# A change to a kernel

A Trainium2 kernel in raw Bass. Each change is traced through the code before it is run; then its result is given, and at the end why.

## The inputs

From the reference program:

~~~python
D_MODEL = 1024
BATCH = 1
SEQ = 512
DEPTH = 2
CTX_LEN = 256
GRID_W = 64
BLOCK = 128
WINDOW = 128
ROPE_BASE = 10000.0
EPS = 1e-6
N_MOD = 6
D_FF = 4 * D_MODEL
A_HEADS = 4
A_HEAD_DIM = D_MODEL // 8
A_WIDTH = A_HEADS * A_HEAD_DIM
A_GATES = 4 * A_HEADS
B_HEADS = 8
B_KV_HEADS = 2
B_HEAD_DIM = D_MODEL // 16
B_WIDTH = B_HEADS * B_HEAD_DIM
B_KV_WIDTH = B_KV_HEADS * B_HEAD_DIM
AB_IN = 4 * A_WIDTH + A_GATES + B_WIDTH + 2 * B_KV_WIDTH
AB_OUT = A_WIDTH + B_WIDTH
C_HEADS = 8
C_KV_HEADS = 2
C_HEAD_DIM = D_MODEL // 8
C_WIDTH = C_HEADS * C_HEAD_DIM
C_KV_WIDTH = C_KV_HEADS * C_HEAD_DIM
C_IN = C_WIDTH + 2 * C_KV_WIDTH
D_MIX = D_MODEL
HEAD_DIM = 64
A_WIDTH_2 = A_HEADS * HEAD_DIM
A_CHUNK = 128
B_DK = 64
B_DV = 64
B_WIDTH_2 = B_HEADS * B_DV
B_CONV = 4
B_CHUNK = 64
C_HEADS_2 = 4
C_DK = 32
C_DV = 64
C_KEY = C_HEADS_2 * C_DK
C_WIDTH_2 = C_HEADS_2 * C_DV
C_RANK = 16
C_TAU = 16.0
C_CHUNK = 64
D_FF_2 = 2816
ALPHA = (2.0 * DEPTH) ** 0.25
EPS_2 = 1e-5
def setup_inputs(seed=0):
    out = dict(first_inputs(seed))
    for name, value in second_inputs(seed + 1).items():
        if name != "x":
            out[name + "_2"] = value
    return out
def setup_inputs(seed=0):
    import zlib
    import numpy as np
    out = dict(_drawn_inputs(seed))
    spreads = {}
    factors = {'norm1_g': 3.129,
     'mlstm_norm_g': 8.0,
     'swa_q_norm_g': 8.0,
     'swa_k_norm_g': 8.0,
     'swa_sink': 8.0,
     'c_q_norm_g': 8.0,
     'c_k_norm_g': 8.0,
     'sgu_ln_g_2': 8.0,
     'sgu_ln_b_2': 57.543,
     'sgu_b_2': 3.502,
     'gdn_norm_g_2': 2.838,
     'gla_gate_b_2': 8.0,
     'gla_norm_g_2': 5.131}
    for name, (base, spread) in spreads.items():
        noise = np.random.default_rng([zlib.crc32(name.encode()), seed]).standard_normal(out[name].shape)
        drawn = base * np.exp(spread * noise) if base else spread * noise
        out[name] = __import__('jax').numpy.asarray(drawn.astype(out[name].dtype))
    for name, factor in factors.items():
        out[name] = (out[name] * factor).astype(out[name].dtype)
    return out
~~~

## The kernel

This version passes the check below. Parts that the changes do not touch are left out, as marked.

~~~python
from contextlib import ExitStack
import numpy as np
import concourse.bass as bass
from concourse import mybir
F32 = mybir.dt.float32
F32R = mybir.dt.float32r
ALU = mybir.AluOpType
ACT = mybir.ActivationFunctionType
AX = mybir.AxisListType.X
P = 128
D = 1024
KD = D // P
CTX = 256
SEQ = 512
TOK = CTX + SEQ
# ... lines 16 to 21 left out
ALPHA = 4.0 ** 0.25
NEG = -1e30
ALL = [(0, 384), (384, 768)]
LAT = [(256, 768)]
# ... lines 26 to 45 left out
    at, out = 0, {}
# ... lines 47 to 86 left out
def ftiles(w, cols, kt=KD):
# ... lines 88 to 102 left out
def ttiles(w, cols, kt=KD):
# ... lines 104 to 130 left out
class Signal:
    def __init__(self, sem):
        self.sem = sem
        self.seen = {}
    def at(self, who, k):
        return self.seen.get(who, 0) + k + 1
    def advance(self, who, n):
        self.seen[who] = self.seen.get(who, 0) + n
    def next(self, who, step=1):
        self.seen[who] = self.seen.get(who, 0) + step
        return self.seen[who]
class Out:
    def __init__(self, bank, ready, who, freed, reuse):
        self.bank, self.ready, self.who, self.freed, self.reuse = bank, ready, who, freed, reuse
class Banks:
    def __init__(self):
        self.n, self.done, self.user = 0, {"act": 0, "dve": 0}, [None] * 8
        self.first = 0
    def take(self, who):
        bank = self.first + self.n % (8 - self.first)
        self.n += 1
        self.done[who] += 1
        out = Out(bank, self.n, who, self.done[who], self.user[bank])
        self.user[bank] = (who, self.done[who])
        return out
def program(nc, xT_d, vec_d, shared_d, first_d, second_d, gup_d, sguw_d, sgub_d, crow_d, ada_d, w_d, out_d):
    with ExitStack() as ctx:
        def sb(name, cols):
            return ctx.enter_context(nc.sbuf_tensor(name, [P, cols], F32))
        def signal(name):
            return Signal(ctx.enter_context(nc.semaphore(name)))
# ... lines 162 to 165 left out
        XH = ctx.enter_context(nc.sbuf_tensor("XH", [P, 2 * KD, TOK], F32))
        X, H = XH[:, 0:KD, :], XH[:, KD:2 * KD, :]
        H_r = nc.alloc_sbuf_tensor_at("H_r", [P, KD, TOK], F32R, offset=nc.sbuf_base - KD * TOK * 4)
# ... lines 169 to 175 left out
        mods = ctx.enter_context(nc.sbuf_tensor("mods", [P, 2, 2, 48], F32))
        amul = ctx.enter_context(nc.sbuf_tensor("amul", [P, 2, 2, 2, 8], F32))
        cs = ctx.enter_context(nc.sbuf_tensor("cs", [P, 8, 2], F32))
        small = sb("small", 160)
        PS = ctx.enter_context(nc.psum_tensor("PS", [P, 8, 512], F32))
        def V(name, i=0, n=1):
            return vec[:, VOFF[name][0] + i:VOFF[name][0] + i + n]
        def C(name, i=0, n=P):
            if name in SHARED_AT:
                return con[:, SHARED_AT[name] + i:SHARED_AT[name] + i + n]
            at = FIRST_AT[name] if name in FIRST_AT else SECOND_AT[name]
            return con2[:, at + i:at + i + n]
        def area(at, *dims, of=arena):
            n = int(np.prod(dims))
            assert at + n <= ARENA, (at, n)
            a = of[:, at:at + n]
            if len(dims) == 2:
                return a.rearrange("p (a b) -> p a b", a=dims[0])
            if len(dims) == 3:
                return a.rearrange("p (a b c) -> p a b c", a=dims[0], b=dims[1])
            return a
# ... lines 197 to 206 left out
        evac = {"act": signal("evacuated_by_act"), "dve": signal("evacuated_by_dve")}
# ... lines 208 to 212 left out
        ada_done = signal("ada_products_ready")
        sq_ready = signal("squares_ready")
        sum_ready = signal("sums_ready")
        std_ready = signal("std_ready")
        norm_ready = signal("normed_ready")
        mean_used = signal("mean_used")
        affine_done = signal("norm_scaled")
# ... lines 220 to 226 stand in the diff
        def v_link(dve, ins):
            ins.then_inc(dve_step.sem, 1)
            dve.wait_ge(dve_step.sem, dve_step.next("dve"))
        def end_stage(eng, who):
            eng.drain().then_inc(stage.sem, 1)
            eng.wait_ge(stage.sem, stage.next(who, 3))
        class Weights:
# ... lines 234 to 255 left out
            at = RAW_SLABS
            order = []
            inputs = 0
        def split_up_to(dve, slab):
            while Splits.at < min(slab, N_SLABS):
                n = Splits.at
                dve.wait_ge(slab_loaded[n % RING].sem, 16 * (n // RING + 1))
# ... lines 263 to 295 stand in the diff
                    if o.reuse:
# ... lines 297 to 302 stand in the diff
                        w_hi, w_lo, last_of_slab = split_tiles(pe, t["n"])
                        for o, (lo, hi) in zip(t["outs"], t["segs"]):
                            x_hi, x_lo = t["rhs"](k, lo, hi)
                            for j, (w, x) in enumerate(((w_hi, x_hi), (w_hi, x_lo), (w_lo, x_hi))):
                                flags = dict(start=(k == 0 and j == 0), stop=(k == kt - 1 and j == 2))
                                if t["mode"] == "F":
                                    ins = pe.matmul(PS[:, o.bank, 0:hi - lo], w[:, 0, :], x, **flags)
                                else:
                                    ins = pe.matmul(PS[:, o.bank, 0:t["n"] * P], x, w.rearrange("p a b -> p (a b)"), **flags)
                            if k == kt - 1:
                                ins.then_inc(mm_done.sem, 1)
                        if last_of_slab:
                            if k == kt - 1:
# ... lines 316 to 324 stand in the diff
                t["last_slab"] = tiles[n - 1]["last_slab"]
            return tiles
        ada_loaded = [signal(f"ada_half_loaded{i}") for i in range(ADA_SLOTS)]
        ada_used = signal("ada_half_used")
        def ada_slot(n):
            return (rstd, mean, ada_extra)[n % ADA_SLOTS]
        def ada_fetch(act, n):
# ... lines 332 to 338 left out
        def ada_half(dve, n):
# ... lines 340 to 342 left out
            def summed(s, out):
                at = ada_col(l, m, s) + half
                return nc.vector.scalar_tensor_tensor(out=out, in0=w, scalar=1.0, in1=silu_rows[s][:, 512 * half:512 * half + 512],
                                                      op0=ALU.mult, op1=ALU.mult, accum_out=small[:, at:at + 1])
            if l == 0 or m < ADA_FIRST:
                v_link(dve, summed(1, scratch[:]))
            summed(0, w).then_inc(ada_used.sem, 1)
        def ada_close(dve, l, lo, hi):
            dve.wait_ge(ada_used.sem, 2 * ADA_LATER.index((l, hi - 1)) + 2)
            step = ada_col(l, lo + 1, 0) - ada_col(l, lo, 0)
            for s in range(step // 2):
                at, out = ada_col(l, lo, s), mods[:, l, s, lo:hi]
                parts = [small[:, at + f:at + f + step * (hi - lo - 1) + 1:step] for f in range(2)]
                v_link(dve, nc.vector.tensor_tensor(out, parts[0], parts[1], ALU.add))
                v_link(dve, nc.vector.tensor_tensor(out, out, V("ada_b", 48 * l + lo, hi - lo), ALU.add))
# ... lines 358 to 361 left out
        def gain(l, s, n):
            g = V("norm1_g" if n == 0 else "norm2_g", 8 * l, 8)
            return nc.vector.scalar_tensor_tensor(out=amul[:, l, s, n, :], in0=mods[:, l, s, 24 * n + 8:24 * n + 16],
                                                  scalar=1.0, in1=g, op0=ALU.add, op1=ALU.mult)
        def ada_over(tiles, halves, per):
            for i, n in enumerate(halves):
                tiles[i // per].setdefault("ada_load", []).append(n)
                tiles[i // per + 1].setdefault("ada_sum", []).append(n)
            return -(-len(halves) // per) + 1
        def gemm_evac(eng, who, tiles):
            for i, t in enumerate(tiles + [dict(late=None), dict(late=None)]):
                if who == "act" and i >= 2 and tiles[i - 2]["late"]:
                    tiles[i - 2]["late"](eng)
                if i >= len(tiles):
                    continue
# ... lines 377 to 383 stand in the diff
                    for n in t.get("ada_sum", []):
# ... lines 385 to 390 stand in the diff
                        width = hi - lo if t["mode"] == "F" else t["n"] * P
# ... lines 392 to 397 stand in the diff
        def planned(n):
            Planned.at += n
            return (Planned.at - 1) // SLAB
        def ftile(rhs, segs, who, ev, kt=KD, post=None, late=None):
            return dict(mode="F", n=1, kt=kt, segs=segs, rhs=rhs, ev=ev, post=post, late=late, outs=[banks.take(who) for _ in segs],
                        last_slab=planned(kt))
        def ttile(rhs, toks, n, who, ev):
            return dict(mode="T", n=n, kt=KD, segs=[(P * t, P * t + P) for t in toks], rhs=rhs, ev=ev, post=None, late=None,
                        outs=[banks.take(who) for _ in toks], last_slab=planned(KD * n))
        XHI = area(18464, KD, TOK, of=arena_r)
        XHI2 = area(20480, KD, SEQ, of=arena_r)
# ... lines 409 to 417 left out
        def split_tiles_of(src, second, segs):
            Fresh.need = []
            for k in range(KD):
# ... lines 421 to 423 left out
        def split_dve(src, second, segs):
            def fn(dve):
                for k in range(KD):
# ... lines 427 to 431 left out
        def copy_act(dst, scale=1.0):
            def ev(eng, ps, lo, hi):
                return nc.scalar.activation(dst(lo, hi), ps, ACT.Copy, scale=scale)
            return ev
        def func_act(dst, func):
            def ev(eng, ps, lo, hi):
                return nc.scalar.activation(dst(lo, hi), ps, func)
            return ev
        def copy_dve(dst):
            def ev(eng, ps, lo, hi):
                return nc.vector.tensor_copy(dst(lo, hi), ps)
            return ev
        def streams(lo, hi):
            return [(s, max(lo, a), min(hi, b)) for s, a, b in ((1, 0, CTX), (0, CTX, TOK)) if max(lo, a) < min(hi, b)]
        scratch = sb("scratch", 512)
        diags = scratch
        rstd = sb("rstd", 512)
        mean = sb("mean", 512)
        ada_extra = sb("ada_extra", 512)
        silu_ctx = sb("silu_ctx", D)
        silu_rows = (con2[:, FIRST_AT["cos128"]:FIRST_AT["cos128"] + D], silu_ctx[:])
        def root(i):
            return mean if i == 1 else rstd
# ... lines 455 to 460 stand in the diff
                nc.scalar.activation(r, r, ACT.Exp, scale=-0.5).then_inc(std_ready.sem, 1)
# ... lines 462 to 471 stand in the diff
            a_link(act, ins)
            for i in range(len(segs)):
                power(i)
            for k in range(KD):
                for lo, hi in segs:
                    act.wait_ge(norm_ready.sem, norm_ready.next("act"))
                    affine(act, k, lo, hi).then_inc(affine_done.sem, 1)
        def norm_pe(pe, segs):
            for i, (lo, hi) in enumerate(segs):
                for k in range(KD):
                    pe.wait_ge(sq_ready.sem, sq_ready.next("pe"))
# ... lines 483 to 493 stand in the diff
                high_part(xhi(centred, k, lo, hi), (X if centred else H)[:, k, lo:hi]).then_inc(xhi_ready.sem, 1)
                Splits.order.append(("input", Splits.inputs))
                Splits.inputs += 1
# ... lines 497 to 502 stand in the diff
                    high(parts[n - 2][0], *segs[parts[n - 2][1]])
            for k, i in parts[-2:]:
                high(k, *segs[i])
        tmp_sq = area(0, KD, TOK)
        def modulate(l, n):
            def affine(act, k, lo, hi):
                for s, a, b in streams(lo, hi):
                    ins = nc.scalar.activation(H[:, k, a:b], H[:, k, a:b], ACT.Identity,
                                               bias=mods[:, l, s, 24 * n + k:24 * n + k + 1], scale=amul[:, l, s, n, k:k + 1])
                return ins
            return affine
        def layer_norm_affine(name, l):
            def affine(act, k, lo, hi):
                return nc.scalar.activation(X[:, k, lo:hi], H[:, k, lo:hi], ACT.Identity, bias=V(name + "_b", 8 * l + k),
                                            scale=V(name + "_g", 8 * l + k))
# ... lines 518 to 521 left out
        def ada_act(act):
            act.dma_start(con[:], shared_d).then_inc(loaded.sem, 16)
            act.dma_start(con2[:, 0:FIRST_AT["cos128"]], first_d[:, 0:FIRST_AT["cos128"]]).then_inc(loaded.sem, 16)
            act.dma_start(X[:], xT_d.rearrange("(k p) t -> p k t", p=P)).then_inc(loaded.sem, 16)
# ... lines 526 to 528 left out
            nc.scalar.activation(cs[:, :, 0], V("c", 0, 8), ACT.Silu)
            nc.scalar.activation(cs[:, :, 1], V("c_ctx", 0, 8), ACT.Silu).then_inc(silu_c.sem, 1)
# ... lines 531 to 536 left out
        def ada_pe(pe):
            pe.wait_ge(silu_c.sem, 1)
            for i in range(N_ADA):
                for k in range(KD):
                    w, last_of_slab = raw_tiles(pe, 4)
                    ins = pe.matmul(PS[0:2, 2 + i, :], cs[:, k, :], w.rearrange("p a b -> p (a b)"), start=(k == 0), stop=(k == KD - 1))
                    if last_of_slab:
                        if k == KD - 1:
# ... lines 545 to 550 left out
            for m in range(ADA_FIRST):
                ins = pe.transpose(PS[:, 0, 2 * m:2 * m + 2], ada_rows[0:2, P * m:P * m + P], C("ident")[0:2, 0:2])
            ins.then_inc(ada_done.sem, 1)
        def ada_dve(dve):
# ... lines 555 to 557 left out
            for s in range(2):
                v_link(dve, nc.vector.tensor_tensor(mods[:, 0, s, 0:ADA_FIRST],
                                                    PS[:, 0, 0:2 * ADA_FIRST].rearrange("p (m s) -> p m s", s=2)[:, :, s],
                                                    V("ada_b", 0, ADA_FIRST), ALU.add))
# ... lines 562 to 565 left out
        def head_norm(items, at):
# ... lines 567 to 571 left out
            def act_fn(act):
                for g in range(0, len(items), per):
                    group = range(g, min(g + per, len(items)))
                    for i in group:
                        if i >= HSQ:
                            act.wait_ge(hn_sum.sem, hn_sum.at("act", i - HSQ))
                        nc.scalar.activation(sq[i % HSQ][:, 0:width(items[i])], items[i][0], ACT.Square).then_inc(hn_sq.sem, 1)
# ... lines 579 to 590 left out
            def pe_fn(pe):
                for i, it in enumerate(items):
# ... lines 593 to 595 left out
                    pe.matmul(PS[:, i % 8, 0:width(it)], C(it[2]), sq[i % HSQ][:, 0:width(it)], start=True, stop=True).then_inc(hn_sum.sem, 1)
# ... lines 597 to 610 left out
        def rope(tiles, d, at):
            def pe_fn(pe):
                for i, t in enumerate(tiles):
                    if i >= 4:
                        pe.wait_ge(rope_used.sem, rope_used.at("pe", i - 4))
                    pe.matmul(PS[:, i % 4, :], C(f"rot{d}"), t, start=True, stop=True).then_inc(rope_rot.sem, 1)
# ... lines 617 to 631 left out
        def attention(groups, scale, p_at, pt_at, by_diagonal):
# ... lines 633 to 683 left out
            def dve_fn(dve):
                for i in range(n + 1):
# ... lines 686 to 700 left out
                    if i >= 1:
# ... lines 702 to 707 left out
                        if by_diagonal:
                            if u >= 3:
                                dve.wait_ge(at_t.sem, at_t.at("dve", u - 3))
                            nc.vector.tensor_scalar(diag(u), C("ident"), col(u, 5), None, ALU.mult).then_inc(at_n.sem, 1)
# ... lines 712 to 717 left out
            def act_fn(act):
                for i in range(n + 4):
# ... lines 720 to 728 left out
                    if 2 <= i < n + 2:
# ... lines 730 to 735 left out
                        kt = len(key_tiles(g))
                        src = PS[:, 4:6, :].rearrange("p a b -> p (a b)")[:, 0:kt * P].rearrange("p (a b) -> p a b", a=kt)
                        nc.scalar.activation(turned[gi % 2][:, 0:kt, j * P:j * P + P], src, ACT.Copy).then_inc(at_tc.sem, 1)
# ... lines 739 to 773 left out
        def out_plan(l, segs):
            banks.first = 2
            tiles = with_sums([ftile(x_h, segs, "dve", residual(l, 16, m)) for m in range(KD)], "squares")
            banks.first = 0
            return together(tiles, 2 if len(segs) == 2 else 4)
        def split_hidden(h_hi, h, h_lo):
            def post(dve, o, lo, hi):
                dve.wait_ge(evac[o.who].sem, o.freed)
                v_link(dve, high_part(h_hi(lo, hi), h(lo, hi)))
                nc.vector.tensor_tensor(h_lo(lo, hi), h(lo, hi), h_hi(lo, hi).bitcast(F32), ALU.subtract).then_inc(hidden_ready.sem, 1)
# ... lines 784 to 794 left out
        def mlp_plans(l, segs):
# ... lines 796 to 798 left out
            h_hi, h, h_lo = area(0, n, w, of=arena_r), area(n * w, n, w), area(n * w, n, w, of=arena_r)
# ... lines 800 to 807 left out
            for q in range(PARTS[l]):
# ... lines 809 to 811 left out
                down = ([ftile(lambda k, lo, hi: (h_hi[:, k, lo - off:hi - off], h_lo[:, k, lo - off:hi - off]), segs, "dve",
                               residual(l, 40, m), kt=n) for m in range(KD)])
                out += down_tiles(with_sums(down, "squares") if l == 0 and q == PARTS[l] - 1 else down, len(segs), n)
# ... lines 815 to 829 left out
        def gates_act(act):
# ... lines 831 to 834 left out
            nc.scalar.activation(T1, T1, ACT.Ln, bias=V("one")[0:64]).then_inc(gate_act.sem, 1)
# ... lines 836 to 839 left out
        def gates_dve(dve):
# ... lines 841 to 851 left out
            nc.vector.tensor_tensor(g_, g_, F_, ALU.subtract).then_inc(gate_rows.sem, 1)
# ... lines 853 to 882 left out
        def mlstm_pe(pe):
# ... lines 884 to 900 left out
            for n, (i, s) in enumerate(STEPS):
# ... lines 902 to 909 left out
                for d in range(2):
                    a, b, _ = reach(d, s, lo, hi)
                    for u in range(a // P, b // P):
                        first = 0 if d == 0 or lo else u
# ... lines 914 to 917 left out
        def mlstm_act(act):
            def squares(i):
# ... lines 920 to 923 left out
            for n, (i, s) in enumerate(STEPS):
# ... lines 925 to 929 left out
                for d in range(2):
                    a, b, q = reach(d, s, lo, hi)
                    bias = gt[:, s, d, h:h + 1]
# ... lines 933 to 941 left out
        def mlstm_dve(dve):
# ... lines 943 to 951 left out
            def divide(i):
# ... lines 953 to 955 left out
                sums = PS[:, 4:8, :].rearrange("p (d b) (u c) -> p d b u c", d=2, u=2)
# ... lines 957 to 1013 left out
        def dup_pe(pe):
            for n in range(2):
                for j, (a, b) in enumerate(ALL):
                    ins = pe.matmul(PS[:, 2 * n + j, 0:b - a], C(f"dup{n}"), kb[:, a:b], start=True, stop=True)
            ins.then_inc(dup_ready.sem, 1)
        def dup_act(act):
            act.wait_ge(dup_ready.sem, 1)
            for n in range(2):
                for j, (a, b) in enumerate(ALL):
                    nc.scalar.activation(kd[:, n, a:b], PS[:, 2 * n + j, 0:b - a], ACT.Copy)
        def b_groups():
            out = []
            for blk in range(NT):
# ... lines 1027 to 1032 left out
                for kv in range(2):
                    heads = [4 * kv + j for j in range(4)]
                    half = [64 * (h % 2) for h in heads]
                    def put(ps, kv=kv, blk=blk):
                        for par in range(2):
                            ins = nc.scalar.activation(H[64 * par:64 * par + 64, 4 + 2 * kv:6 + 2 * kv, blk * P:blk * P + P],
                                                       ps[:, par::2, :], ACT.Copy)
                        return ins
                    out.append(dict(q=[qb[o:o + 64, h // 2, blk * P:blk * P + P] for h, o in zip(heads, half)],
                                    k=[kd[o:o + 64, kv, :] for o in half], v=lambda kt, kv=kv: vb[:, kt, 64 * kv:64 * kv + 64],
                                    lat=lat, masks=masks, sinks=[V("sink", h) for h in heads], put=put, m=64))
# ... lines 1044 to 1046 left out
        kc = area(4096, 2, TOK)
        vc = area(5632, 6, 256)
        def c_plan():
            t = [ftile(x_h, LAT, "act", copy_act(to_lat(qc[:, m, :]))) for m in range(8)]
            t += [ftile(x_h, ALL, "dve", copy_dve(to(kc[:, m, :]))) for m in range(2)]
# ... lines 1052 to 1055 left out
        qk_norm_c = head_norm([(qc[:, m, :], qc[:, m, :], "ones", 1.0 / P, "eps1", V("c_q"), None) for m in range(8)]
                              + [(kc[:, m, a:b], kc[:, m, a:b], "ones", 1.0 / P, "eps1", V("c_k"), None) for m in range(2) for a, b in ALL], 18432)
        rope_c = rope([qc[:, m, :] for m in range(8)] + [kc[:, m, CTX:TOK] for m in range(2)], 128, 18432)
        def c_groups():
            out = []
            for blk in range(NLT):
                for kv in range(2):
                    def put(ps, kv=kv, blk=blk):
                        return nc.scalar.activation(H[:, 4 * kv:4 * kv + 4, CTX + blk * P:CTX + blk * P + P], ps, ACT.Copy)
                    out.append(dict(q=[qc[:, 4 * kv + j, blk * P:blk * P + P] for j in range(4)], k=[kc[:, kv, :]] * 4,
                                    v=lambda kt, kv=kv: vc[:, kt, P * kv:P * kv + P], lat=(CTX, TOK), masks=[], sinks=None, put=put, m=P))
# ... lines 1067 to 1078 left out
        XL = X[:, :, CTX:TOK]
        Y = H[:, :, CTX:TOK]
        def ffn_plans(l):
            n = FF2 // P // PARTS[2]
            h_hi, h, h_lo = area(0, n, SEQ, of=arena_r), area(n * SEQ, n, SEQ), area(n * SEQ, n, SEQ, of=arena_r)
            out = []
            banks.first = 2
            for q in range(PARTS[2]):
                up = []
                for m in range(n):
# ... lines 1089 to 1105 stand in the diff
            return out
        cv, cv_done = signal("convolved"), signal("silu_of_conv_done")
        def conv_dve(l, t):
            y, x = area(SC + 2048 + 512 * (t % 4), 512), qkv[:, t, :]
            tap = [V("conv", 48 * l + 12 * i + t) for i in range(4)]
            def post(dve, o, lo, hi):
                dve.wait_ge(evac[o.who].sem, o.freed)
# ... lines 1113 to 1127 left out
        def in_plan(l):
# ... lines 1129 to 1131 left out
            for i, d in enumerate(dsts):
                if i < 4:
                    t.append(ftile(x_x, LAT, "act", func_act(to_lat(d), ACT.Gelu_apprx_tanh)))
                elif i < 16:
                    t.append(ftile(x_x, LAT, "act", copy_act(to_lat(d)), post=conv_dve(l, i - 4), late=conv_act(i - 4)))
                elif i < 20 or i in (24, 25):
                    t.append(ftile(x_x, LAT, "act", func_act(to_lat(d), ACT.Silu)))
                else:
                    t.append(ftile(x_x, LAT, "dve", copy_dve(to_lat(d))))
            t.append(ttile(x_x, range(NCT, NT), 2, "act", copy_act(lambda lo, hi: vg[:, lo // P - NCT, :])))
            return together(t, 4)
# ... lines 1143 to 1150 stand in the diff
            banks.first = 0
            return together(tiles, 4)
        sg_mean, sg_sq, sg_std, sg_v, sg_t, sg_tc, sg_z, sg_w = (signal(n) for n in (
            "sgu_centred", "sgu_squares", "sgu_std", "sgu_v_normed", "sgu_v_turned", "sgu_v_token_major", "sgu_mixed", "sgu_w_masked"))
        wsT = area(SC, 4, P)
        bs_row = area(SC + 512, 512)
        gup = area(SC + 1024, P)
        vt = area(SC + 1536, 4, 256)
        sq2 = area(SC + 2560, 2, 512)
        def sgu_act(act):
            act.wait_ge(sg_mean.sem, sg_mean.next("act"))
            for t in range(2):
                ins = nc.scalar.activation(sq2[:, t, :], vp_[:, t, :], ACT.Square)
            ins.then_inc(sg_sq.sem, 1)
            act.wait_ge(sg_t.sem, sg_t.next("act"))
            a_link(act, nc.scalar.activation(rstd[:], PS[:, 1, :], ACT.Ln, bias=V("eps2"), scale=1.0 / 256))
            nc.scalar.activation(rstd[:], rstd[:], ACT.Exp, scale=-0.5).then_inc(sg_std.sem, 1)
# ... lines 1168 to 1170 left out
        def sgu_pe(pe):
            for t in range(2):
                ins = pe.matmul(PS[:, 0, :], C("ones"), vp_[:, t, :], start=(t == 0), stop=(t == 1))
            ins.then_inc(sg_z.sem, 1)
            pe.wait_ge(sg_sq.sem, sg_sq.next("pe"))
            for t in range(2):
                ins = pe.matmul(PS[:, 1, :], C("ones"), sq2[:, t, :], start=(t == 0), stop=(t == 1))
            ins.then_inc(sg_t.sem, 1)
            pe.wait_ge(sg_v.sem, sg_v.next("pe"))
            for n in range(NLT):
                for t in range(2):
                    ins = pe.transpose(PS[:, 2 + n // 2, 256 * (n % 2) + P * t:256 * (n % 2) + P * t + P],
                                       vp_[:, t, P * n:P * n + P], C("ident"))
# ... lines 1184 to 1186 left out
            for h in range(4):
                o = 64 * (h % 2)
                for n in range(NLT):
                    dst = PS[o:o + 64, 4 + h // 2, P * n:P * n + P]
                    pe.matmul(dst, vt[:, n, 64 * h:64 * h + 64], wsT[:, h, :], start=True, stop=False)
                    ins = pe.matmul(dst, C("ones")[0:1, 0:64], bs_row[0:1, P * h:P * h + P], start=False, stop=True)
            ins.then_inc(sg_z.sem, 1)
        def sgu_dve(dve, l):
            dve.wait_ge(small_loaded.sem, 64 + 48 * l)
            nc.vector.tensor_tensor(wsT, wsT, C("m_ge").unsqueeze(1).to_broadcast([P, 4, P]), ALU.mult).then_inc(sg_w.sem, 1)
            dve.wait_ge(sg_z.sem, sg_z.next("dve"))
            v_link(dve, nc.vector.tensor_scalar(mean[:], PS[:, 0, :], 1.0 / 256, None, ALU.mult))
            for t in range(2):
                ins = nc.vector.tensor_tensor(vp_[:, t, :], vp_[:, t, :], mean[:], ALU.subtract)
# ... lines 1201 to 1203 left out
            for t in range(2):
                v_link(dve, nc.vector.tensor_tensor(vp_[:, t, :], vp_[:, t, :], rstd[:], ALU.mult))
                ins = nc.vector.tensor_scalar(vp_[:, t, :], vp_[:, t, :], V("sgu_g", 2 * l + t), V("sgu_b", 2 * l + t), ALU.mult, ALU.add)
# ... lines 1207 to 1215 left out
        gtg = small[:, 48:56]
# ... lines 1217 to 1222 left out
        def gla_act(act, l):
            act.wait_ge(ga_low.sem, ga_low.next("act"))
            a_link(act, nc.scalar.activation(bc, PS[:, 0, :], ACT.Identity, bias=V("gla_gb", l)))
            a_link(act, nc.scalar.activation(qd_, bc, ACT.Abs))
            a_link(act, nc.scalar.activation(qd_, qd_, ACT.Exp, scale=-1.0))
            nc.scalar.activation(qd_, qd_, ACT.Ln, bias=V("one")).then_inc(ga_log.sem, 1)
# ... lines 1229 to 1235 left out
        def gla_dve(dve, l):
# ... lines 1237 to 1241 left out
            nc.vector.tensor_tensor(kdec.rearrange("p (c t) -> p c t", t=64), b3[:, :, 63:64].to_broadcast([P, 8, 64]), b3,
                                    ALU.subtract).then_inc(ga_cum.sem, 1)
# ... lines 1244 to 1253 left out
            for h in range(4):
                dve.wait_ge(ga_s.sem, ga_s.next("dve"))
                nc.vector.tensor_tensor(pTg[:, :, P * h:P * h + P], PS[:, GS[h], :].rearrange("p (n t) -> p n t", n=4),
                                        C("m_gla").unsqueeze(1).to_broadcast([P, 4, P]), ALU.mult).then_inc(ga_pt.sem, 1)
# ... lines 1258 to 1296 left out
        def rows_act(act, l):
# ... lines 1298 to 1303 left out
            nc.scalar.activation(small[0:8, 56:57], V("a_log", l)[0:8], ACT.Exp).then_inc(gr_exp.sem, 1)
# ... lines 1305 to 1310 left out
        def rows_dve(dve, l):
# ... lines 1312 to 1319 left out
            nc.vector.tensor_tensor(s1.rearrange("p (c t) -> p c t", t=P), r3[:, :, P - 1:P].to_broadcast([8, 4, P]), r3,
                                    ALU.subtract).then_inc(gr_rows.sem, 1)
# ... lines 1322 to 1378 left out
        def solve_pe(pe):
            for p in range(4):
                if p >= 1:
                    pe.wait_ge(so_kb.sem, so_kb.at("pe", p - 1))
                pe.matmul(PS[:, 0, :], C("selp", P * p)[0:8], R4[0:8, :], start=True, stop=True).then_inc(so_beta.sem, 1)
# ... lines 1384 to 1499 left out
        S = area(11264, 4, P)
# ... lines 1501 to 1508 left out
        def rec_pe(pe):
# ... lines 1510 to 1516 left out
            for p in range(4):
                if p >= 2:
                    pe.wait_ge(re_qd.sem, re_qd.next("pe"))
                pe.matmul(PS[:, 1 + p % 2, :], C("selp", P * p)[0:8], egx[0:8, :], start=True, stop=True).then_inc(re_eg.sem, 1)
# ... lines 1521 to 1545 left out
            re_gtx.advance("pe", 1)
        def rec_act(act):
# ... lines 1548 to 1555 left out
            re_o.advance("act", 4)
        def rec_dve(dve):
# ... lines 1558 to 1562 left out
            for n in range(4):
                if n >= 1:
                    dve.wait_ge(re_w.sem, re_w.next("dve"))
                    nc.vector.tensor_tensor(rr, vtok[:, n, :], PS[:, 0, :], ALU.subtract).then_inc(re_r.sem, 1)
                if n < 3:
                    dve.wait_ge(re_s.sem, re_s.next("dve"))
                    blocks_of = C("blk64").unsqueeze(1).to_broadcast([P, 4, P])
# ... lines 1570 to 1579 left out
        gdn_norm = [head_norm([(Y[:, 2 + p, :], Y[:, 2 + p, :], "blk64", 1.0 / 64, "eps2", V("gdn_g", l), zp[:, p, :]) for p in range(4)], SC)
# ... lines 1581 to 1589 left out
                act.dma_start(gup[0:16, :], gup_d[l]).then_inc(small_loaded.sem, 16)
            return fn
        stages = []
        def add(pe=None, act=None, dve=None, barrier=True):
            stages.append((pe, act, dve, barrier))
        def add_gemm(tiles, before=None):
            tiles[0]["input_ready"] = (xlo_ready, Fresh.need)
            def act_fn(e):
# ... lines 1598 to 1606 stand in the diff
                norm_dve(e, segs, centred)
            add(None if summed else lambda e: norm_pe(e, segs),
                lambda e: norm_act(e, segs, eps, centred, affine, summed), dve_fn, barrier=last)
            split_tiles_of(X if centred else H, centred, segs)
        def add_split(src, second, segs):
            add(None, None, split_dve(src, second, segs), barrier=False)
            split_tiles_of(src, second, segs)
        add(ada_pe, ada_act, ada_dve)
        add_norm(ALL, "eps1", False, modulate(0, 0), summed=False, before=lambda e: split_up_to(e, RAW_SLABS + 3))
# ... lines 1616 to 1623 left out
        add_split(H, False, ALL)
# ... lines 1625 to 1628 left out
        add_gemm(c_plan(), before=rope_act)
# ... lines 1630 to 1632 left out
        add_split(H, False, LAT)
        add_gemm(out_plan(1, LAT))
        add_norm(LAT, "eps1", False, modulate(1, 1))
        add_gemm(mlp_plans(1, LAT))
        add_split(X, True, LAT)
        for l in range(2):
            add_gemm(ffn_plans(l), before=second_loads(l))
            add_norm(LAT, "eps2", True, layer_norm_affine("ln1", l))
# ... lines 1641 to 1649 left out
            add_split(H, True, LAT)
            add_gemm(mix_plan())
            add_norm(LAT, "eps2", True, layer_norm_affine("ln2", l))
            add_gemm(ffn_plans(l))
            add_norm(LAT, "eps2", True, layer_norm_affine("ln3", l), last=(l == 1))
        block = ctx.enter_context(nc.Block())
        @block.tensor
        def _(pe):
            for pe_part, _, _, barrier in stages:
                if pe_part:
                    pe_part(pe)
                if barrier:
                    end_stage(pe, "pe")
        @block.scalar
        def _(act):
            for _, act_part, _, barrier in stages:
                if act_part:
                    act_part(act)
                if barrier:
                    end_stage(act, "act")
        @block.vector
        def _(dve):
            for _, _, dve_part, barrier in stages:
                if dve_part:
                    dve_part(dve)
                if barrier:
                    end_stage(dve, "dve")
        @block.gpsimd
        def _(pool):
            for kind, n in Splits.order:
                if kind == "slab":
                    slot = n % RING
                    pool.wait_ge(hi_ready.sem, n - RAW_SLABS + 1)
                    nc.gpsimd.tensor_tensor(ring_lo[:, slot, :, :], ring[:, slot, :, :], ring_hi[:, slot, :, :].bitcast(F32),
                                            ALU.subtract).then_inc(lo_ready.sem, 1)
                else:
                    src, x_hi, x_lo = split_inputs[n]
                    pool.wait_ge(xhi_ready.sem, n + 1)
                    nc.gpsimd.tensor_tensor(x_lo, src, x_hi.bitcast(F32), ALU.subtract).then_inc(xlo_ready.sem, 1)
        @block.sync
        def _(sp):
# ... lines 1691 to 1696 left out
            sp.wait_ge(stage.sem, 3 * sum(barrier for _, _, _, barrier in stages))
            sp.dma_start(out_d.rearrange("(k p) t -> p k t", p=P), X[:, :, CTX:TOK]).then_inc(stored.sem, 16)
            sp.wait_ge(stored.sem, 16)
def kernel(**inputs):
# ... lines 1701 to 1726 left out
        for c, n, at in pieces:
# ... lines 1728 to 1743 left out
    shared, first, second = consts()
# ... lines 1745 to 1749 left out
    ins, args = {}, []
# ... lines 1751 to 1758 left out
~~~

## The check

Each version is built for the chip and then run in the instruction-level simulator with its race detector on. The run must end, and the outputs must be finite and agree with the reference within bounds. A version can fail by a data race, a semaphore race, a deadlock, NaN or inf, wrong values, a read of memory that it has not written, or a refusal by the build. The simulator fills memory that was never written with NaN and refuses most reads of bytes that still belong to an earlier tile.

## Change 1, to the kernel above

~~~diff
--- before.py
+++ after.py
@@ -220,7 +220,9 @@
         xhi_ready = signal("input_high_parts_ready")
         xlo_ready = signal("input_low_parts_ready")
         hidden_ready = signal("hidden_low_parts_ready")
-        tile_sq, tile_sq_used = signal("tile_squares_ready"), signal("tile_squares_used")
+        tile_sq, tile_acc = signal("tile_squares_ready"), signal("tile_squares_added")
+        part_add, part_sum = signal("tiles_added"), signal("tile_sums_ready")
+        first_mean, first_used, var_ready = signal("first_mean_summed"), signal("first_mean_copied"), signal("variance_ready")
         def a_link(act, ins):
             ins.then_inc(act_step.sem, 1)
             act.wait_ge(act_step.sem, act_step.next("act"))
@@ -263,33 +265,98 @@
                 high_part(ring_hi[:, n % RING, :, :], ring[:, n % RING, :, :]).then_inc(hi_ready.sem, 1)
                 Splits.order.append(("slab", n))
                 Splits.at += 1
+        def sq_buf(t, m, lo, hi):
+            if t["sums"] == "mean":
+                return area(16384 + 512 * m, 512)
+            return area(12288 + TOK * m, TOK)[:, lo:hi]
+        def first_mean_pe(pe):
+            pe.wait_ge(part_sum.sem, part_sum.next("pe"))
+            pe.matmul(PS[:, 1, :], C("ones"), scratch[:], start=True, stop=True).then_inc(first_mean.sem, 1)
         def row_sums_pe(pe, t):
-            for i, (o, (lo, hi)) in enumerate(zip(t["outs"], t["segs"])):
-                flags = dict(start=(t["m"] == 0), stop=(t["m"] == KD - 1))
-                if t["sums"] == "mean":
-                    pe.wait_ge(evac["dve"].sem, o.freed)
-                    pe.matmul(PS[:, 1, 0:hi - lo], C("ones"), X[:, t["m"], lo:hi], **flags)
-                else:
-                    pe.wait_ge(tile_sq.sem, tile_sq.next("pe"))
-                    pe.matmul(PS[:, i, 0:hi - lo], C("ones"), sq_buf(t, i)[:, 0:hi - lo], **flags).then_inc(tile_sq_used.sem, 1)
-        def sq_buf(t, i):
-            return area(16384 + 512 * ((t["m"] * len(t["segs"]) + i) % 4), 512)
+            if t["sums"] == "mean":
+                (o,), ((lo, hi),) = t["outs"], t["segs"]
+                pe.wait_ge(part_sum.sem, part_sum.next("pe"))
+                pe.wait_ge(first_used.sem, first_used.next("pe"))
+                pe.matmul(PS[:, 1, :], C("ones"), scratch[:], start=True, stop=False)
+                pe.wait_ge(tile_acc.sem, tile_acc.next("pe", KD - 2))
+                pe.matmul(PS[:, 0, :], C("ones"), sq_buf(t, 0, lo, hi), start=True, stop=False)
+                pe.wait_ge(evac["dve"].sem, o.freed)
+                pe.matmul(PS[:, 1, :], C("ones"), X[:, t["m"], lo:hi], start=False, stop=True).then_inc(sum_ready.sem, 1)
+                pe.wait_ge(tile_sq.sem, tile_sq.next("pe", KD))
+                pe.matmul(PS[:, 0, :], C("ones"), sq_buf(t, t["m"], lo, hi), start=False, stop=True).then_inc(sum_ready.sem, 1)
+                return
+            n = len(t["segs"])
+            for i, (lo, hi) in enumerate(t["segs"]):
+                pe.wait_ge(tile_acc.sem, tile_acc.at("pe", (KD - 3) * n + i))
+                pe.matmul(PS[:, i, 0:hi - lo], C("ones"), sq_buf(t, 0, lo, hi), start=True, stop=False)
+            for i, (lo, hi) in enumerate(t["segs"]):
+                pe.wait_ge(tile_sq.sem, tile_sq.at("pe", (KD - 1) * n + i))
+                pe.matmul(PS[:, i, 0:hi - lo], C("ones"), sq_buf(t, t["m"], lo, hi), start=False, stop=True).then_inc(sum_ready.sem, 1)
+            tile_acc.advance("pe", (KD - 2) * n)
+            tile_sq.advance("pe", KD * n)
         def squares_act(act, t):
-            for i, (o, (lo, hi)) in enumerate(zip(t["outs"], t["segs"])):
-                j = t["m"] * len(t["segs"]) + i
+            m = t["m"]
+            if m == KD - 2:
+                nc.scalar.activation(small[:, 159:160], V("one"), ACT.Ln)
+            if t["sums"] == "mean":
+                for k in range(KD - 3) if m == KD - 4 else range(m, m + 1) if m >= KD - 3 else ():
+                    act.wait_ge(mean_used.sem, mean_used.next("act"))
+                    buf = sq_buf(t, k, *t["segs"][0])
+                    nc.scalar.activation(buf, buf, ACT.Square).then_inc(tile_sq.sem, 1)
+                return
+            for o, (lo, hi) in zip(t["outs"], t["segs"]):
                 act.wait_ge(evac["dve"].sem, o.freed)
-                if j >= 4:
-                    act.wait_ge(tile_sq_used.sem, tile_sq_used.at("act", j - 4))
-                nc.scalar.activation(sq_buf(t, i)[:, 0:hi - lo], X[:, t["m"], lo:hi], ACT.Square).then_inc(tile_sq.sem, 1)
-            if t["m"] == KD - 1:
-                tile_sq_used.advance("act", KD * len(t["segs"]))
+                nc.scalar.activation(sq_buf(t, m, lo, hi), X[:, m, lo:hi], ACT.Square).then_inc(tile_sq.sem, 1)
+        def square_sums(dve, t, ms):
+            n = len(t["segs"])
+            for m in ms:
+                for i, (lo, hi) in enumerate(t["segs"]):
+                    dve.wait_ge(tile_sq.sem, tile_sq.at("dve", m * n + i))
+                    if m >= 2:
+                        dve.wait_ge(tile_acc.sem, tile_acc.at("dve", (m - 2) * n + i))
+                    acc = sq_buf(t, 0, lo, hi)
+                    nc.vector.tensor_tensor(acc, acc, sq_buf(t, m, lo, hi), ALU.add).then_inc(tile_acc.sem, 1)
+            if KD - 2 in ms:
+                tile_sq.advance("dve", n * KD)
+                tile_acc.advance("dve", n * (KD - 2))
+        def sums_ahead_dve(dve, t):
+            m = t["m"]
+            if t["sums"] == "squares":
+                if m >= 2:
+                    square_sums(dve, t, [m - 1])
+                return
+            if m == KD - 3:
+                (lo, hi), = t["segs"]
+                dve.wait_ge(first_mean.sem, first_mean.next("dve"))
+                nc.vector.tensor_scalar(ada_extra[:], PS[:, 1, :], 1.0 / D, None, ALU.mult)
+                nc.vector.tensor_scalar(mean[:], PS[:, 1, :], 2.0 / D, None, ALU.mult).then_inc(first_used.sem, 1)
+                dve.wait_ge(first_used.sem, first_used.next("dve"))
+                for k in range(m):
+                    nc.vector.tensor_tensor(sq_buf(t, k, lo, hi), X[:, k, lo:hi], mean[:], ALU.subtract).then_inc(mean_used.sem, 1)
+            if m == KD - 1:
+                square_sums(dve, t, [KD - 3, KD - 2])
+        def sums_dve(dve, t):
+            m = t["m"]
+            if t["sums"] == "squares":
+                return
+            (o,), ((lo, hi),) = t["outs"], t["segs"]
+            dve.wait_ge(evac["dve"].sem, o.freed)
+            if m in (1, 5):
+                ins = nc.vector.tensor_tensor(scratch[:], X[:, m - 1, lo:hi], X[:, m, lo:hi], ALU.add)
+            if m in (2, 3, 6):
+                dve.wait_ge(part_add.sem, part_add.next("dve"))
+                ins = nc.vector.tensor_tensor(scratch[:], scratch[:], X[:, m, lo:hi], ALU.add)
+            if m in (1, 2, 5):
+                ins.then_inc(part_add.sem, 1)
+            if m in (3, 6):
+                ins.then_inc(part_sum.sem, 1)
+            if m >= KD - 3:
+                nc.vector.tensor_tensor(sq_buf(t, m, lo, hi), X[:, m, lo:hi], mean[:], ALU.subtract).then_inc(mean_used.sem, 1)
+            if m == KD - 2:
+                square_sums(dve, t, range(1, KD - 3))
         def gemm_pe(pe, tiles):
-            at, summed = 0, 0
+            at = 0
             while at < len(tiles):
-                for t in tiles[summed:max(summed, at - 1)]:
-                    if "sums" in t:
-                        row_sums_pe(pe, t)
-                summed = max(summed, at - 1)
                 unit = tiles[at:at + tiles[at].get("together", 1)]
                 at += len(unit)
                 for o in [o for t in unit for o in t["outs"]]:
@@ -297,6 +364,8 @@
                         pe.wait_ge(evac[o.reuse[0]].sem, o.reuse[1])
                 kt = unit[0]["kt"]
                 for k in range(kt):
+                    if k == 2 and unit[0].get("sums") == "mean" and unit[0]["m"] == KD - 3:
+                        first_mean_pe(pe)
                     if "input_ready" in unit[0]:
                         pe.wait_ge(unit[0]["input_ready"][0].sem, unit[0]["input_ready"][1][k])
                     for t in unit:
@@ -316,9 +385,8 @@
                                 Weights.used.append((mm_done, t["outs"][-1].ready))
                             else:
                                 used_up(ins)
-            for t in tiles[summed:]:
-                if "sums" in t:
-                    row_sums_pe(pe, t)
+            if "sums" in tiles[-1]:
+                row_sums_pe(pe, tiles[-1])
         def together(tiles, n):
             tiles[0]["together"] = n
             for t in tiles[:n]:
@@ -377,7 +445,7 @@
                 if who == "act":
                     for n in t.get("ada_load", []):
                         ada_fetch(eng, n)
-                if who == "act" and t.get("sums") == "squares":
+                if who == "act" and "sums" in t:
                     squares_act(eng, t)
                 if who == "dve":
                     split_up_to(eng, t["last_slab"] + 3)
@@ -385,6 +453,8 @@
                         ada_half(eng, n)
                     if "ada_close" in t:
                         ada_close(eng, *t["ada_close"])
+                    if "sums" in t:
+                        sums_ahead_dve(eng, t)
                 for o, (lo, hi) in zip(t["outs"], t["segs"]):
                     if o.who == who:
                         eng.wait_ge(mm_done.sem, o.ready)
@@ -392,6 +462,8 @@
                         t["ev"](eng, PS[:, o.bank, 0:width], lo, hi).then_inc(evac[who].sem, 1)
                     if who == "dve" and t["post"]:
                         t["post"](eng, o, lo, hi)
+                if who == "dve" and "sums" in t:
+                    sums_dve(eng, t)
         banks = Banks()
         class Planned:
             at = RAW_SLABS * SLAB
@@ -455,6 +527,8 @@
         def norm_act(act, segs, eps, centred, affine, summed):
             def log(i):
                 lo, hi = segs[i]
+                if centred:
+                    return nc.scalar.activation(rstd[:], rstd[:], ACT.Ln, bias=V(eps))
                 return nc.scalar.activation(root(i)[:, 0:hi - lo], PS[:, i, 0:hi - lo], ACT.Ln, bias=V(eps), scale=1.0 / D)
             def power(i):
                 r = root(i)[:, 0:segs[i][1] - segs[i][0]]
@@ -462,10 +536,12 @@
             if not summed:
                 for lo, hi in segs:
                     for k in range(KD):
-                        if centred:
-                            act.wait_ge(mean_used.sem, mean_used.next("act"))
-                        nc.scalar.activation(tmp_sq[:, k, lo:hi], (H if centred else X)[:, k, lo:hi], ACT.Square).then_inc(sq_ready.sem, 1)
+                        nc.scalar.activation(tmp_sq[:, k, lo:hi], X[:, k, lo:hi], ACT.Square).then_inc(sq_ready.sem, 1)
                 nc.scalar.activation(small[:, 159:160], V("one"), ACT.Ln)
+            if centred:
+                sum_ready.advance("act", 2)
+                act.wait_ge(var_ready.sem, var_ready.next("act"))
+            else:
                 act.wait_ge(sum_ready.sem, sum_ready.next("act", len(segs)))
             for i in range(len(segs)):
                 ins = log(i)
@@ -483,11 +559,24 @@
                     ins = pe.matmul(PS[:, i, 0:hi - lo], C("ones"), tmp_sq[:, k, lo:hi], start=(k == 0), stop=(k == KD - 1))
                 ins.then_inc(sum_ready.sem, 1)
         def norm_dve(dve, segs, centred):
+            def centre(k):
+                (lo, hi), = segs
+                return nc.vector.tensor_tensor(H[:, k, lo:hi], X[:, k, lo:hi], mean[:], ALU.subtract)
             if centred:
-                (lo, hi), = segs
-                v_link(dve, nc.vector.tensor_scalar(mean[:, 0:hi - lo], PS[:, 1, 0:hi - lo], 1.0 / D, None, ALU.mult))
-                for k in range(KD):
-                    nc.vector.tensor_tensor(H[:, k, lo:hi], X[:, k, lo:hi], mean[:, 0:hi - lo], ALU.subtract).then_inc(mean_used.sem, 1)
+                dve.wait_ge(sum_ready.sem, sum_ready.next("dve"))
+                v_link(dve, nc.vector.scalar_tensor_tensor(out=scratch[:], in0=PS[:, 1, :], scalar=1.0 / D, in1=ada_extra[:],
+                                                           op0=ALU.mult, op1=ALU.subtract))
+                v_link(dve, nc.vector.tensor_tensor(scratch[:], scratch[:], scratch[:], ALU.mult))
+                dve.wait_ge(sum_ready.sem, sum_ready.next("dve"))
+                nc.vector.scalar_tensor_tensor(out=rstd[:], in0=PS[:, 0, :], scalar=1.0 / D, in1=scratch[:],
+                                               op0=ALU.mult, op1=ALU.subtract).then_inc(var_ready.sem, 1)
+                v_link(dve, nc.vector.scalar_tensor_tensor(out=mean[:], in0=PS[:, 1, :], scalar=1.0 / D, in1=ada_extra[:],
+                                                           op0=ALU.mult, op1=ALU.add))
+                for k in range(4):
+                    ins = centre(k)
+                v_link(dve, ins)
+            else:
+                sum_ready.advance("dve", len(segs))
             dve.wait_ge(std_ready.sem, std_ready.next("dve", len(segs)))
             def high(k, lo, hi):
                 dve.wait_ge(affine_done.sem, affine_done.next("dve"))
@@ -497,6 +586,8 @@
             parts = [(k, i) for k in range(KD) for i in range(len(segs))]
             for n, (k, i) in enumerate(parts):
                 lo, hi = segs[i]
+                if centred and k >= 4:
+                    v_link(dve, centre(k))
                 nc.vector.tensor_tensor(H[:, k, lo:hi], (H if centred else X)[:, k, lo:hi], root(i)[:, 0:hi - lo],
                                         ALU.mult).then_inc(norm_ready.sem, 1)
                 if n >= 2:
@@ -1089,17 +1180,15 @@
                     a = ftile(x_x, LAT, "act", lambda eng, ps, lo, hi, m=m: nc.scalar.activation(h[:, m, :], ps, ACT.Silu))
                     def times(eng, ps, lo, hi, m=m, gate_out=a["outs"][0]):
                         eng.wait_ge(evac["act"].sem, gate_out.freed)
-                        return nc.vector.tensor_tensor(h[:, m, :], h[:, m, :], ps, ALU.mult)
+                        return nc.vector.scalar_tensor_tensor(out=h[:, m, :], in0=h[:, m, :], scalar=0.5, in1=ps, op0=ALU.mult, op1=ALU.mult)
                     up += [a, ftile(x_x, LAT, "dve", times, post=split_hidden(*(
                         lambda lo, hi, m=m, part=part: part[:, m, :] for part in (h_hi, h, h_lo))))]
-                def half_add(m, first):
+                def add_to(m, first):
                     def ev(eng, ps, lo, hi):
-                        if first:
-                            v_link(eng, nc.vector.tensor_scalar(X[:, m, lo:hi], X[:, m, lo:hi], ALPHA, None, ALU.mult))
-                        return nc.vector.scalar_tensor_tensor(out=X[:, m, lo:hi], in0=ps, scalar=0.5, in1=X[:, m, lo:hi],
+                        return nc.vector.scalar_tensor_tensor(out=X[:, m, lo:hi], in0=X[:, m, lo:hi], scalar=ALPHA if first else 1.0, in1=ps,
                                                               op0=ALU.mult, op1=ALU.add)
                     return ev
-                down = [ftile(lambda k, lo, hi: (h_hi[:, k, :], h_lo[:, k, :]), LAT, "dve", half_add(m, q == 0), kt=n)
+                down = [ftile(lambda k, lo, hi: (h_hi[:, k, :], h_lo[:, k, :]), LAT, "dve", add_to(m, q == 0), kt=n)
                         for m in range(KD)]
                 out += (together(up, 4) if q == 0 else up) + down_tiles(with_sums(down, "mean") if q == PARTS[2] - 1 else down, 1, n)
             banks.first = 0
@@ -1143,8 +1232,8 @@
         def mix_plan():
             def ev_for(m):
                 def ev(eng, ps, lo, hi):
-                    v_link(eng, nc.vector.tensor_scalar(X[:, m, lo:hi], X[:, m, lo:hi], ALPHA, None, ALU.mult))
-                    return nc.vector.tensor_tensor(X[:, m, lo:hi], X[:, m, lo:hi], ps, ALU.add)
+                    return nc.vector.scalar_tensor_tensor(out=X[:, m, lo:hi], in0=X[:, m, lo:hi], scalar=ALPHA, in1=ps,
+                                                          op0=ALU.mult, op1=ALU.add)
                 return ev
             banks.first = 2
             tiles = with_sums([ftile(x_x, LAT, "dve", ev_for(m)) for m in range(KD)], "mean")
@@ -1598,9 +1687,8 @@
                 if before:
                     before(e)
                 gemm_evac(e, "act", tiles)
-            add(lambda e: gemm_pe(e, tiles), act_fn, lambda e: gemm_evac(e, "dve", tiles))
+            add(lambda e: gemm_pe(e, tiles), act_fn, lambda e: gemm_evac(e, "dve", tiles), barrier="sums" not in tiles[-1])
         def add_norm(segs, eps, centred, affine, summed=True, before=None, last=False):
-            summed = summed and not centred
             def dve_fn(e):
                 if before:
                     before(e)
~~~

### Trace

**Step 1. The diff, hunk by hunk.**
- Signals: `tile_sq_used` goes; `tile_acc`, `part_add`, `part_sum`, `first_mean`, `first_used`, `var_ready` come.
- `sq_buf`: mean mode at 16384+512m (to 20480), squares mode at 12288+768m (to 18432).
- `row_sums_pe` runs once, after all tiles; DVE adds seven squares into buffer 0; `first_mean_pe` uses bank 1 and `scratch`.
- `gemm_pe`: lagged sums removed; mid-tile call at m=5, k=2.
- `gemm_evac`: ACT squares in both modes; DVE work before and after each evacuation.
- `norm_act`, `norm_dve`: centred variance comes through `rstd`, `scratch`, `ada_extra`; centring of k>=4 is interleaved.
- `ffn_plans`, `mix_plan`: 0.5 and ALPHA folded into one instruction.
- `add_gemm`: no barrier if the last tile has sums; centred norms now count as summed.

**Step 2. Arithmetic of the mean path.** `scratch` is X0+X1 at m=1, +X2, +X3. Bank 1 gives D·a. `ada_extra`=a, `mean`=2a. At m=5 `scratch`=X4+X5, then +X6; PE adds X7, so bank 1 gives D·b. Squares are of X−2a. The norm forms `scratch`=b−a, squares it, and `rstd`=E[(X−2a)²]−(b−a)². The true mean minus 2a is b−a, so this is the variance. `mean`=b+a is right. No tile is missing: X4 enters at `X[:, m - 1, lo:hi]` with m=5.

**Step 3. Counts, mean mode, one gemm.**
- `part_add`: increments at 1, 2, 5; waits at 2, 3, 6. Three and three.
- `part_sum`: increments at 3 and 6; PE waits once in `first_mean_pe`, once at the end.
- `first_mean`: one increment, one DVE wait. `first_used`: one increment, one DVE and one PE wait.
- `mean_used`: five at tile 5, then m=5, 6, 7, total 8. ACT takes five at m=4, then one each at 5, 6, 7.
- `tile_sq`: 8; DVE advances 8, PE `next("pe", KD)`.
- `tile_acc`: m=1..6, so 6; PE `next("pe", KD - 2)`=6.

All agree.

**Step 4. Counts, squares mode, n=2.** ACT's index is m·2+i. DVE at tile m adds m−1: tiles 2..7 give 12 increments. The add of tile 6, segment i, has index 5·2+i; PE waits `at((KD - 3) * n + i)`, the same. The predecessor wait `(m - 2) * n + i` is the add of m−1. Advances are 12 and 16 on both readers. `sum_ready` rises by 2; ACT `next(..., 2)`, DVE `advance`. For a centred norm PE adds 2, DVE takes two `next`, ACT advances 2. The unsummed first norm also increments per segment.

**Step 5. Can the new waits form a cycle?** PE at tile 5, k=2 waits for `part_sum` from DVE's tile 3, whose matmuls precede it. DVE at tile 5 waits for `first_mean`, which needs nothing later than that. ACT blocks inside tile 4 on DVE's tile 5; all sum tiles evacuate on "dve", so DVE needs nothing from that block. At tile 6, `square_sums(dve, t, range(1, KD - 3))` needs squares 0..4, done by ACT at its tile 4. At tile 7 it needs squares 5 and 6, whose `mean_used` came before. PE's final waits follow all its tile matmuls. In squares mode, DVE's tile m waits for square m−1, which ACT issues once evacuation m−1 has landed; an `ada_fetch` blocked on a DVE half is released because `ada_half` precedes `sums_ahead_dve`. No cycle there.

**Step 6. Is tile 5 the head of a unit?** `mix_plan` groups four, leaving 4..7 single if the rest keep the default `get("together", 1)`. For ffn, `down_tiles` is left out; a group containing tile 5 not at its head would never issue `first_mean`. The printed lines neither show nor exclude it.

**Step 7. Arena overlap.** Is buffer space live? For mlp l=0, `h_hi` starts at 0 and `h` at n·w with w=768. Old square buffers began at 16384 beside a live `XHI` at 18464, which bounds 2·n·768 by 16384, so n is at most 8 as a divisor of 32 and h ends at 12288 at the latest. New squares are 12288..18432: adjacent on both sides. In ffn, n=11 gives 11264 as the end of h; buffers 16384..20480 stop exactly at `XHI2`. Span 18432..20480 is new in mean mode. `SC` is left out; its small loads stayed clear of the old 16384..18432, and whether any lie above is not printed.

**Step 8. Write-after-read on scratch, mean and bank 1.** `scratch` is rewritten at m=5 after DVE waited for `first_mean`, so PE's read is over. PE restarts bank 1 only after `first_used`, attached to the second bank read; the Trainium skill's page on the Vector engine's neighbours (PSUM page) calls the VectorE queue strict FIFO, so the first read is also done. The norm overwrites `scratch` after `sum_ready`, whose matmul follows the scratch matmul; the TensorE page says matmuls complete in program order. Same-engine reads of fresh data have waits: `first_used`, `part_add`, the own `evac["dve"]` wait, `tile_acc`, and `v_link` in the norm.

**Step 9. Removed barrier.** The norm starts while others finish the gemm.
- DVE writes H (`centre`) after `sum_ready`, after every matmul that may read H_r.
- ACT's first `rstd`/`mean` write in squares mode follows `sum_ready`, which follows the DVE's tile-7 add, issued after any `ada_half` and `ada_close` of that tile.
- ACT's affine writes X[k] after `norm_ready` k, itself after `centre(k)`; later `centre` calls read other k.
- Pool's low parts of the previous input are complete, since PE waited for `input_ready` on every k.
- The next gemm's PE may write bank 0 or 1 only after its `input_ready`: xlo, from `high`, from `affine_done`, from `norm_ready`, which comes after `std_ready` and after all bank reads.
- `end_stage` counts only where `barrier` is true, and the SP total sums the same flags.

**Step 10. Removed mean_used waits and the tail of the norm.** The old wait before Square sits now in `squares_act`. `var_ready` orders DVE's `rstd` with ACT's Ln. `std_ready` then orders the multiply. The four first centres are closed by `v_link(dve, ins)`, later ones each by their own.

**Step 11. Legality and folded factors.** Each `scalar_tensor_tensor` has one PSUM tensor, within the one-PSUM-input rule of the Trainium skill's PSUM page. `h` carries 0.5 before its split, then X·ALPHA+ps on q==0 and X·1.0+ps later: the same value as before. Banks 0 and 1 each hold one open group, tiles use 2..7 by `banks.first = 2`. Five more semaphores net; the total is left out.

**Step 12. Weighing.** No printed line yields a race, a miscount or a wrong value. The riskiest new access is the bank-1 restart together with the reuse of `scratch` across engines, closed by `pe.wait_ge(first_used.sem, ...)` and DVE's `first_mean` wait. What stays open is the grouping in `down_tiles` and the contents of 18432..20480. The forecast is a pass, with a hang at tile 5 as the main alternative.

Verdict before the run: it passes the check (chance of passing: 84 in 100).

### Result

The version passed the check. It also gave the right result on a Trainium2 chip.

## Why change 1 passed

A near version failed with a data race:

~~~text
PsumBankConflict: PSUM bank conflict (core 0): DVE READ(PS) and the earlier PE WRITE(PS) both use PSUM bank 0, partitions 0-31, and nothing orders them: the earlier instruction is PE instruction #9377 and engine DVE is only synchronized with PE instructions through #9376.
Prior Instruction I-10606 :  PE Matmult wait:S[squares_ready]>=17 out=[dt.float32@PS_set:[[4096, 128], [1, 512]]] in=[dt.float32@arena_set+256:[[24608, 128], [1, 512]], dt.float32@con_set+128:[[640, 128], [1, 128]]] start_tensor_calc=True stop_tensor_calc=False tile_size=(128, 128) tile_position=(0, 0) 
[cut]
~~~

From that version to this one:

~~~diff
--- before.py
+++ after.py
@@ -1690,5 +1690,4 @@
             add(lambda e: gemm_pe(e, tiles), act_fn, lambda e: gemm_evac(e, "dve", tiles), barrier="sums" not in tiles[-1])
         def add_norm(segs, eps, centred, affine, summed=True, before=None, last=False):
-            summed = summed and not centred
             def dve_fn(e):
                 if before:
~~~

The easiest place to break is bank 0 after the barrier between a "mean" GEMM and its centred norm is gone. In the passing version `row_sums_pe` closes bank 0 with its last matmul, the DVE waits twice on `sum_ready`, then reads `PS[:, 0, :]` into `rstd`. Deleting `summed = summed and not centred` leaves `summed` true, so `add(None if summed else ...)` gives PE no norm part and nothing rewrites bank 0.

The near version keeps that line. Each centred norm then also runs `norm_pe`, and ACT squares X into `tmp_sq`. The message fits: `squares_ready`>=17 is the first square after the 16 of the opening norm (8 k, two segments). The input `arena_set+256` is `tmp_sq[:, 0, 256:768]`, and `start_tensor_calc=True` restarts bank 0. The DVE is ordered only through PE #9376, likely the last matmul of `row_sums_pe`; #9377 follows it. The DVE read is likely the variance one.

Before the change the same line was safe: the GEMM ended in a barrier, and `norm_dve` read only bank 1 of PSUM. The deciding rule comes from the message and the PSUM page: two engines on one bank and quadrant need an order, reads included.

The trace in hindsight. Step 9 decided it, with the count of `sum_ready` in step 4. Step 1 noted that "centred norms now count as summed", but no later step asked what `norm_pe` would do to bank 0 otherwise, the very fault of the near version. Step 1 is false in "DVE adds seven squares into buffer 0": six are added, m=1 to 6, onto square 0. Step 6 (`down_tiles`) and step 7 (`SC`, the part counts, the width w) rest on left-out lines; that small loads "stayed clear" of the old buffers was a guess. Step 7 is also false in "Span 18432..20480 is new in mean mode": the old mean path summed X directly and used no square buffer in the GEMM, so all of 16384..20480 is new there. Its "adjacent on both sides" is loose too: 18432 ends 32 columns before `XHI` at 18464. The pass settles that the grouping does not hang at tile 5, and shows no harmful overlap in 16384..20480.

To carry over. When a change drops the barrier between the stage that fills a PSUM bank and the stage that reads it, list every later matmul that still restarts that bank, and check that the old path producing the same sums is no longer issued.
